# A change to a kernel

A Trainium2 kernel in raw Bass. Each change is traced through the code before it is run; then its result is given, and at the end why.

## The inputs

From the reference program:

~~~python
D_MODEL = 2048
BATCH = 1
SEQ = 256
DEPTH = 1
DEC_BATCH = 8
DEC_SEQ = 4
PAST_LEN = 2048
PAGE_SIZE = 128
ATT_HEADS = 8
KV_HEADS = 2
HEAD_DIM = 128
GROUP = ATT_HEADS // KV_HEADS
ROT_DIM = HEAD_DIM // 4
ROPE_THETA = 500000.0
IDX_HEADS = 16
IDX_DIM = 64
IDX_ROT_DIM = IDX_DIM // 4
IDX_SCALE = (IDX_HEADS ** -0.5) * (IDX_DIM ** -0.5)
TOPK_MAX = 256
Q_BLOCK = 128
SSM_WIDTH = 512
SSM_GROUP = 16
SSM_GROUPS = SSM_WIDTH // SSM_GROUP
SSM_STATE = 64
D_FF = 5504
CONV_W = 3
PLE_DIM = 256
EPS = 1e-6
ATT_Q_W = ATT_HEADS * HEAD_DIM
ATT_KV_W = KV_HEADS * HEAD_DIM
IDX_Q_W = IDX_HEADS * IDX_DIM
IN_SIZES = (ATT_Q_W, ATT_KV_W, ATT_KV_W, IDX_Q_W, IDX_DIM, IDX_HEADS, SSM_WIDTH, D_MODEL, D_MODEL)
IN_SPLITS = tuple(int(s) for s in np.cumsum(IN_SIZES)[:-1])
IN_WIDTH = int(sum(IN_SIZES))
kernel_name = "dsa_s5_gated_hybrid_step"
F32 = jnp.float32
~~~

The reference program's inputs, by name, type and shape:

~~~text
x_prompt: float32 [1, 256, 2048]
x_sample: float32 [8, 4, 2048]
cache_k: float32 [1, 160, 128, 2, 128]
cache_v: float32 [1, 160, 128, 2, 128]
cache_idx_k: float32 [1, 160, 128, 64]
state_ssm_re: float32 [1, 8, 32, 64]
state_ssm_im: float32 [1, 8, 32, 64]
state_conv: float32 [1, 8, 2, 11008]
page_table: int32 [8, 16]
p_prompt: float32 [1, 1, 256, 256]
p_sample: float32 [1, 8, 4, 256]
g_mix: float32 [1, 2048]
w_in: float32 [1, 2048, 7248]
g_q: float32 [1, 128]
g_k: float32 [1, 128]
ssm_a_re: float32 [1, 32, 64]
ssm_a_im: float32 [1, 32, 64]
ssm_log_dt: float32 [1, 32]
ssm_b_re: float32 [1, 32, 64, 16]
ssm_b_im: float32 [1, 32, 64, 16]
ssm_c_re: float32 [1, 32, 16, 64]
ssm_c_im: float32 [1, 32, 16, 64]
ssm_d: float32 [1, 512]
w_glu: float32 [1, 512, 512]
w_att_br: float32 [1, 1024, 2048]
w_ssm_br: float32 [1, 512, 2048]
w_o: float32 [1, 2048, 2048]
g_ffn: float32 [1, 2048]
w_up: float32 [1, 2048, 11008]
conv_w: float32 [1, 3, 11008]
conv_b: float32 [1, 11008]
w_down: float32 [1, 5504, 2048]
w_ple: float32 [1, 256, 2048]
g_ple: float32 [1, 2048]
g_pg: float32 [1, 2048]
w_pg: float32 [1, 2048, 2048]
~~~

## The kernel

This version passes the check below. Parts that the changes do not touch are left out, as marked.

~~~python
from contextlib import ExitStack
import numpy as np
import concourse.bass as bass
from concourse import mybir
from concourse.alu_op_type import AluOpType as ALU
ACT = mybir.ActivationFunctionType
F32 = mybir.dt.float32
F32R = mybir.dt.float32r
BF16 = mybir.dt.bfloat16
I32 = mybir.dt.int32
AX = mybir.AxisListType.X
P = 128
D = 2048
TP = 256
NB, TQ = 8, 4
TS = NB * TQ
NT = TP + TS
PAST = 2048
PAGE = 128
NPAGE = PAST // PAGE
KD = D // P
HEADS, KVH, HD = 8, 2, 128
GRP = HEADS // KVH
IH, IDIM = 16, 64
TOPK_P = min(256, TP // 4)
TOPK_S = min(256, (PAST + TQ) // 4)
G_SSM, C_SSM, N_SSM = 32, 16, 64
W_SSM = G_SSM * C_SSM
T16 = int(TP ** 0.5)
SPAIR = G_SSM // 2
FF = 5504
FT = FF // P
FG = 8
PLE = 256
EPS = 1e-6
SLOT = PAST // P
MASKED = -1.0e38
TAKEN = -3.0e38
OFF = -1.0e30
MAGIC = 12582912.0
C_Q, C_K, C_V, C_IQ, C_IK, C_U, C_GA = 0, 1024, 1280, 1536, 2560, 2640, 3152
EXT_S = 2 + TP
EXT = EXT_S + NB * (TQ + 2)
CONVN = EXT - 2
R_MIX, R_FFN, R_PG, R_PLE, R_DT, R_ARE, R_AIM, R_GQ, R_GK, R_D = 0, 16, 32, 48, 64, 80, 96, 112, 113, 114
R_ALL = R_D + W_SSM // P
TURN = 2 * np.pi
TURN_HI = 6.28125
TURN_LO = float(TURN - 6.28125)
UP_STEPS = 2 + 2 + 4 + 3 + 3
COARSE = 6144.0
HALF = 0.4999999
def constants():
    f = np.float32
    pos = np.concatenate([np.arange(TP), np.tile(PAST + np.arange(TQ), NB)]).astype(f)
    def rope(width, rot, heads):
# ... lines 57 to 67 left out
        return [np.tile(x, (heads, 1)).astype(f) for x in (cos, sin)] + [big.astype(f)]
# ... lines 69 to 78 left out
    cs = np.zeros((TS, TQ), f)
    off = np.zeros((TS, NB, TQ), f)
# ... lines 81 to 97 left out
                row = j2 * 64 + h * TQ + q
                hs[64 + h, row] = 1
                for b in range(NB):
                    wm[row, b, j2, b * TQ + q] = (IH ** -0.5) * (IDIM ** -0.5)
    c["c_heads"] = hs
    c["c_wmask"] = wm.reshape(P, 2 * NB, TS)
    times = np.tile(np.concatenate([np.arange(T16) * T16, np.arange(T16) + 1]), (P, 1))
    c["c_cols"] = np.concatenate([(np.arange(P) % 8)[:, None], np.full((P, 1), EPS), times], 1).astype(f)
    return c
class Steps:
    def __init__(self, eng, sem):
        self.eng, self.sem, self.n, self.off = eng, sem, 0, None
    def mark(self, ins):
        ins.then_inc(self.sem, 1)
        self.n += 1
        return self.n
    def wait(self):
        self.eng.wait_ge(self.sem, self.n if self.off is None else self.off + self.n)
    def link(self, ins):
        self.mark(ins)
        self.wait()
    def begin(self, i, per):
        self.base, self.per = self.n, per
        self.off = i * per
    def end(self, times):
        assert self.n - self.base == self.per, (self.n - self.base, self.per)
        self.off = None
        self.n = self.base + self.per * times
class Stream:
    SLOTS = 4
    def __init__(self):
        self.c, self.off = 0, None
        self.whole = 0
    def split(self, j=0):
        return self.count(j) - self.whole
    def slot(self, j=0):
        return (self.c + j) % self.SLOTS
    def landed(self, j=0):
        v = 16 * ((self.c + j) // self.SLOTS + 1)
        return v if self.off is None else self.off * (16 // self.SLOTS) + v
    def count(self, j=0):
        v = self.c + j + 1
        return v if self.off is None else self.off + v
    def begin(self, i, per):
        assert per % self.SLOTS == 0
        self.base, self.per, self.off = self.c, per, i * per
    def end(self, times):
        assert self.c - self.base == self.per
        self.off = None
        self.c = self.base + self.per * times
UNITS = {}
# ... lines 149 to 155 left out
U_ALL = _n
def bank(m):
    return 4 + m % 4
class Turns:
    def __init__(self):
        self.k = 0
    def next(self):
        self.k += 1
        return self.k - 1
class Pairs:
    def __init__(self):
        self.s, self.n, self.off = 0, [0, 0], None
    def before(self):
        v = self.n[self.s]
        return v if self.off is None else self.off + v
    def step(self):
        self.n[self.s] += 1
        self.s ^= 1
    def begin(self, i, per):
        self.base, self.per, self.off, self.s0 = list(self.n), per, i * per, self.s
    def end(self, times):
        assert self.s == self.s0 and all(x - y == self.per for x, y in zip(self.n, self.base))
        self.off, self.n = None, [x + self.per * times for x in self.base]
def build(nc, a, o):
    ctx = ExitStack()
    with ctx:
        def sb(name, shape, dt=F32):
            return ctx.enter_context(nc.sbuf_tensor(name, shape, dt))
        def sem(name):
            return ctx.enter_context(nc.semaphore(name))
        def both(name, n):
            with nc.sbuf_tensor(name, [P, n], F32) as plain:
                pass
            return plain, sb(name + "_r", [P, n], F32R)
        def area(x, lo, shape):
            n = int(np.prod(shape))
            names = "abcd"[:len(shape)]
            return x[:, lo:lo + n].rearrange(f"p ({' '.join(names)}) -> p {' '.join(names)}",
                                             **dict(zip(names, shape)))
# ... lines 195 to 219 left out
        x_saved = nc.dram_tensor("x_saved", (P, KD * NT), F32).ap()
        oT = sb("oT", [P, HEADS, NT])
# ... lines 222 to 231 left out
        cols = sb("cols", [P, R_ALL])
        convT = sb("convT", [P, 2 * FT, 20])
        tok = sb("tok", [P, 3, 512 + 80])
        sc = sb("sc", [P, 80])
        rstd = sb("rstd", [P, 2, NT])
        pidx = sb("pidx", [P, NB], I32)
        pidf = sb("pidf", [P, NB])
        pscore = sb("pscore", [P, 2, 2, TP])
        selb = sb("selb", [TS, PAST + TS], BF16)
        ident, turn_q, turn_i, ones = (mats[:, k, :] for k in range(4))
        ropes = area(fg, 0, (4, NT))
        cout = tok[:].rearrange("p a b -> p (a b)")[:, 0:36 * FT].rearrange("p (s f r) -> p s f r", s=2, f=FT)
        ps = ctx.enter_context(nc.psum_tensor("ps", [P, 8, 512], F32))
        landed = [sem(f"weights_landed{s}") for s in range(Stream.SLOTS)]
        used = sem("weights_used")
        out = [sem(f"products_out{s}") for s in range(2)]
        filled = sem("unit_filled")
        freed = [sem(f"unit_freed{s}") for s in range(4)]
        first_in = sem("first_constants_in")
        sined = sem("rotary_sine_part_ready")
        small_ready, trig_ready = sem("small_ready"), sem("trig_ready")
        consts_in, x_in, conv_in, small_in = sem("consts_in"), sem("x_in"), sem("conv_in"), sem("small_in")
        table_in, table_ready = sem("table_in"), sem("table_ready")
        idx_in = [sem(f"idx_keys_in{s}") for s in range(2)]
        x_ready = sem("x_transposed")
        squares, squares_used = sem("squares_ready"), sem("squares_used")
        rstd_ready = sem("root_ready")
        normed = sem("normed")
        a_out = sem("projections_out")
        head_normed, roped, tok_ready = sem("head_normed"), sem("roped"), sem("tok_ready")
        wb_ready = sem("indexer_weights_ready")
        relu_ready, relu_summed, relu_weighed = sem("relu_ready"), sem("relu_summed"), sem("relu_weighed")
        blk_scored, blk_out = sem("block_scored"), sem("block_out")
        pb_ready = sem("prompt_mask_ready")
        sb_ready = sem("sample_mask_ready")
        ssm_in, ssm_tabs = sem("ssm_in"), sem("ssm_tables_ready")
        trig_in, trig_out = sem("angles_ready"), sem("sines_ready")
        state_ready, state_used = sem("states_ready"), sem("states_used")
        y_ready, z_ready, glu_ready = sem("y_ready"), sem("z_ready"), sem("glu_ready")
        ssm_done, state_out = sem("ssm_done"), sem("state_rows_ready")
        p_max, p_exp, p_norm, p_turned = sem("p_max"), sem("p_exp"), sem("p_norm"), sem("p_turned")
        k_in, v_in = [sem(f"k_in{s}") for s in range(2)], [sem(f"v_in{s}") for s in range(2)]
        k_turned, s_scored, s_exp = sem("k_turned"), sem("s_scored"), sem("s_exp")
# ... lines 275 to 282 left out
        vec, sca = sem("vector_steps"), sem("scalar_steps")
# ... lines 284 to 295 left out
        def fill_wait(pe, m):
            if m >= 4:
                pe.wait_ge(freed[m % 4], m // 4)
        def col(r):
            return cols[:, r:r + 1]
        def rows(tt):
            return P if tt < 2 else TS
# ... lines 303 to 320 left out
        bus = area(fx, 2752, (2, NB, SPAIR, TQ))
# ... lines 322 to 331 left out
        trig = [area(fh, 1024 + k * 512, (2, TP)) for k in range(2)]
# ... lines 333 to 335 left out
        turned = area(fw, 0, (2, TP))
# ... lines 337 to 340 left out
        psc = [fw[:, 2560 + k * 256:2816 + k * 256] for k in range(2)]
# ... lines 342 to 366 left out
        C_GLU = 2 + 4 + 8 + 12 + 32
        w_in = a["w_in"][0]
        KC = KD // 2
        def load(sp, st, src, n):
            k = src.shape[0] // P
            if st.off is not None or st.c >= st.SLOTS:
                sp.wait_ge(used, st.count() - st.SLOTS)
            sp.dma_start(ring[:, st.slot(), 0:k * n].rearrange("p (k n) -> p k n", n=n),
                         src.rearrange("(k p) n -> p k n", p=P)).then_inc(landed[st.slot()], 16)
            st.c += 1
        def load_pair(sp, st, w, c0, width=256):
            for kc in range(2):
                load(sp, st, w[kc * KC * P:(kc + 1) * KC * P, bass.ds(c0, width)], width)
        def products(pe, st, pr, rhs, widths, chunks=2, kt=KC, norm=None):
            if pr.off is not None or pr.n[pr.s] > 0:
                pe.wait_ge(out[pr.s], pr.before())
            for kc in range(chunks):
                chunk(pe, st, [(2 * pr.s + n, width) for n, width in enumerate(widths)], rhs, kc * kt, kt,
                      kc == 0, kc == chunks - 1, norm)
            pr.step()
# ... lines 387 to 389 left out
            def tile(x, k, n, width):
                c = k * total + n * P
                return x[:, c:c + width]
# ... lines 393 to 408 left out
        def split_high(act, st, n=2048):
            act.wait_ge(landed[st.slot()], st.landed())
            if st.off is not None or st.c >= 2:
                act.wait_ge(used, st.count() - 2)
            nc.scalar.copy(highs[:, st.c % 2, 0:n], ring[:, st.slot(), 0:n]).then_inc(hi_ready, 1)
            st.c += 1
        def split_low(pool, st, n=2048):
            pool.wait_ge(hi_ready, st.split())
            nc.gpsimd.tensor_tensor(lows[:, st.slot(), 0:n], ring[:, st.slot(), 0:n], highs[:, st.c % 2, 0:n].bitcast(F32),
                                    ALU.subtract).then_inc(lo_ready, 1)
            st.c += 1
        def taken(eng, st, pr, chunks=2):
            s = pr.s
            eng.wait_ge(used, st.count(chunks - 1))
            st.c += chunks
            pr.step()
            return ps[:, 2 * s:2 * s + 2, 0:NT], out[s]
        def walk(st, pr, name):
            pairs, chunks = {"ikw": (1, 2), "u": (2, 2), "iq": (4, 2), "qkv": (6, 2), "gates": (16, 2),
                             "glu": (2, 1), "w_o": (8, 2)}[name]
            for _ in range(pairs):
                st.c += chunks
                pr.step()
        def conv_rows_out(eng, copy, n):
            m = UNITS["cout"] + n
            w = min(512, 2 * FF - n * 512)
            eng.wait_ge(filled, m + 1)
            if n >= 12:
                eng.wait_ge(c_stored[n // 2 % 6], 32 * (n // 2 // 6))
            copy(crow[n // 2 % 6][0:18, n % 2 * 512:n % 2 * 512 + w], ps[0:18, bank(m), 0:w]).then_inc(freed[m % 4], 1)
            eng.wait_ge(freed[m % 4], m // 4 + 1)
            eng.sem_inc(c_turned[n % 2], 1)
        block = ctx.enter_context(nc.Block())
        def ffn(eng, st, pr, up, down, more=()):
            counted = ((st, 48),) + (((pr, 16),) if pr else ()) + tuple(more)
            for j in range(FG):
# ... lines 445 to 527 left out
            def load_up(t):
                for half in range(2):
                    load(sp, st, a["w_up"][0][:, bass.ds(t * P + half * FF, P)], P)
            def load_down(t, k):
                for n in range(8):
                    load(sp, st, a["w_down"][0][bass.ds(t * P, k * P), n * 256:(n + 1) * 256], 256)
# ... lines 534 to 556 left out
        def _(pool):
            st, pl_, G = Stream(), Steps(pool, pool_steps), nc.gpsimd
            for b in range(NB):
                pool.dma_start(pidx[:, b:b + 1], a["page_table"][b].unsqueeze(1).unsqueeze(1).to_broadcast([NPAGE, 8, 1])).then_inc(table_in, 16)
            pool.wait_ge(table_ready, 1)
            rows16 = a["cache_idx_k"][0].rearrange("n (r j) d -> (n r) (j d)", j=SLOT)
            pool.wait_ge(filled, UNITS["conv"] + 4)
            def gather_idx(b):
                nc.gpsimd.indirect_dma_start(fw[:, b % 4 * 1024:(b % 4 + 1) * 1024], None, rows16,
                                             bass.IndirectOffsetOnAxis(ap=pidx[:, b:b + 1], axis=0)
                                             ).then_inc(idx_in[b // 4], 16)
# ... lines 568 to 593 left out
            def lows(n):
                for _ in range(n):
                    split_low(pool, st)
# ... lines 597 to 638 left out
            def gather_k(b):
                if b >= 2:
                    pool.wait_ge(k_used, b - 1)
                G.indirect_dma_start((fk, fh)[b % 2][:, 0:4096], None, rows_k,
                                     bass.IndirectOffsetOnAxis(ap=pidx[:, b:b + 1], axis=0)).then_inc(k_in[b % 2], 16)
            def gather_v(b):
                if b >= 2:
                    pool.wait_ge(pv_done, b - 1)
                if b % 4 == 1:
                    pool.wait_ge(s_scored, b // 4 + 1)
                G.indirect_dma_start(fr[:, b % 2 * 4096:(b % 2 + 1) * 4096], None, rows_v,
                                     bass.IndirectOffsetOnAxis(ap=pidx[:, b:b + 1], axis=0)).then_inc(v_in[b % 2], 16)
# ... lines 651 to 677 left out
        def _(act):
            st, pr, ahead = Stream(), Pairs(), Stream()
            sq = fo.rearrange("p (s n) -> p s n", s=2)
            def square_x(base, quarters=range(4)):
                for q in quarters:
                    if q >= 2:
                        act.wait_ge(squares_used, base + q - 1)
                    nc.scalar.activation(sq[:, q % 2, :], xT[:, 4 * q:4 * q + 4, :].rearrange("p k t -> p (k t)"),
                                         ACT.Square).then_inc(squares, 1)
            def root(m, x, width):
                act.wait_ge(filled, m + 1)
                nc.scalar.activation(x, ps[:, bank(m), 0:NT], ACT.Sqrt, bias=eps, scale=1.0 / width).then_inc(freed[m % 4], 1)
                act.wait_ge(freed[m % 4], m // 4 + 1)
                act.sem_inc(rstd_ready, 1)
            act.wait_ge(first_in, 32)
            def h_highs(nth, groups=range(4)):
                for q in groups:
                    act.wait_ge(h_tmp, nth * 4 + q + 1)
                    nc.scalar.copy(rh[:, q * 4 * NT:(q + 1) * 4 * NT], norm_tmp[:, q % 2, :]).then_inc(h_high, 1)
            act.wait_ge(x_ready, 12)
            square_x(0)
# ... lines 699 to 712 left out
            for j in range(12):
                if j < 10:
                    if j >= 4:
                        act.wait_ge(squares_used, 4 + j - 3)
                    nc.scalar.activation(oT[:, j % 4, :], qkvT[:, j, :], ACT.Square).then_inc(squares, 1)
                if j >= 2:
                    if j >= 6:
                        act.wait_ge(head_normed, j - 5)
                    root(UNITS["qkn"] + j - 2, oT[:, 4 + (j - 2) % 4, :], HD)
            def idx_keys(unit, b0):
                for n in range(8):
                    m = UNITS[unit] + n
                    act.wait_ge(filled, m + 1)
                    nc.scalar.copy(idxT[:, b0 + n // 2, n % 2 * 512:(n % 2 + 1) * 512], ps[:, bank(m), :]).then_inc(freed[m % 4], 1)
            idx_keys("idx", 0)
            act.wait_ge(squares_used, 14)
            for n in range(16 + 24):
# ... lines 730 to 736 left out
                elif n >= 20:
                    act.wait_ge(relu_weighed, n - 19)
                nc.scalar.activation(relu[:, n % 4, 0:w], ps[:, bank(m), 0:w], ACT.Relu).then_inc(freed[m % 4], 1)
                act.wait_ge(freed[m % 4], m // 4 + 1)
                act.sem_inc(relu_ready, 1)
            act.wait_ge(relu_weighed, 24)
# ... lines 743 to 747 left out
            def gate_pairs(i, last):
                for n in range(2):
                    if not (last and n):
                        for _ in range(2):
                            split_high(act, ahead)
                    src, free = taken(act, st, pr)
                    nc.scalar.activation(gates[:, bass.ds(i * 4 + 2 * n, 2), :], src, ACT.Sigmoid).then_inc(free, 1)
            with act.Fori(0, 7) as i:
                for x, per in ((ahead, 4), (st, 4), (pr, 1)):
                    x.begin(i, per)
                gate_pairs(i, False)
            for x in (ahead, st, pr):
                x.end(7)
            gate_pairs(7, True)
            assert ahead.c == st.c
            ahead.c += 2
            act.wait_ge(trig_in, 1)
            for k, (half, sign) in enumerate(((0, -1), (1, 1), (0, 1))):
                nc.scalar.activation(tables[:, k], angle[:, half], ACT.Sin, scale=sign * TURN).then_inc(trig_out, 1)
            U = UNITS["step"]
            scale = HD ** -0.5
            for i in range(16):
                act.wait_ge(p_max, i + 1)
                w = P * (i % 2 + 1)
                nc.scalar.activation(psc[i % 2][:, 0:w], psc[i % 2][:, 0:w], ACT.Exp, bias=sc[:, 2 + i % 2:3 + i % 2], scale=scale,
                                     accum_out=sc[:, 4 + i % 2:5 + i % 2]).then_inc(p_exp, 1)
                m = U + 6 * i + 3
                act.wait_ge(filled, m + 1)
                if i >= 2:
                    act.wait_ge(filled, U + 6 * (i - 2) + 5)
                nc.scalar.copy(ppt[i % 2][:, 0:w // P, :], ps[:, bank(m), 0:w].rearrange("p (k t) -> p k t", t=P)).then_inc(freed[m % 4], 1)
                act.wait_ge(freed[m % 4], m // 4 + 1)
                act.sem_inc(p_turned, 1)
            for q in range(4):
                act.wait_ge(y_ready, q + 1)
                nc.scalar.activation(uT[:, q, :], yt[:, q, :], ACT.Gelu_apprx_tanh).then_inc(z_ready, 1)
            for n in range(2):
                src, free = taken(act, st, pr, 1)
                nc.scalar.activation(sg[:, 2 * n:2 * n + 2, :], src, ACT.Sigmoid).then_inc(free, 1)
            act.wait_ge(glu_ready, 1)
            nc.scalar.copy(z_hi, uT).then_inc(z_high, 1)
            act.dma_start(fx[:, 0:8 * NT], x_saved[:, 0:8 * NT]).then_inc(x_back[0], 16)
            kk = Turns()
            def turn(dst, src):
                k = kk.next()
                if k % 2 == 0:
                    act.wait_ge(k_filled, k + 1)
                    nc.scalar.copy(dst, src(k % 2)).then_inc(k_freed[0], 1)
            for half in range(2):
                for b in range(4 * half, 4 * half + 4):
                    if b == 4:
                        act.wait_ge(pv_done, 4)
# ... lines 800 to 804 left out
                nc.scalar.activation(sp_[:, 0:PAST], ps[:, 4:8, :].rearrange("p k n -> p (k n)"), ACT.Exp, bias=sc[:, 11:12],
                                     scale=scale, accum_out=sc[:, 12:13]).then_inc(s_exp, 1)
                nc.scalar.activation(sp_[:, PAST:PAST + TS], ps[:, 3, 0:TS], ACT.Exp, bias=sc[:, 11:12],
                                     scale=scale, accum_out=sc[:, 13:14]).then_inc(s_exp, 1)
                for n in range(4):
                    turn(spT[:, 4 * n:4 * n + 4, :], lambda s: ps[:, s, :].rearrange("p (j n) -> p j n", j=4))
# ... lines 811 to 825 left out
            act.wait_ge(o_ready, 2)
            nc.scalar.copy(rh[:, 0:HEADS * NT], fo).then_inc(o_high, 1)
            for n in (2048, 1024):
                split_high(act, ahead, n)
            for n in range(8):
                for w in (2048, 1024) if n < 7 else (2048, 2048):
                    split_high(act, ahead, w)
                act.wait_ge(m_sum, n + 1)
                nc.scalar.copy(m_hi[:, 2 * n:2 * n + 2, :], gates[:, 2 * n:2 * n + 2, :]).then_inc(m_high, 1)
            act.wait_ge(merged, 8)
            act.dma_start(fx[:, 8 * NT:], x_saved[:, 8 * NT:]).then_inc(x_back[1], 16)
# ... lines 837 to 847 left out
            def up(t, g, j):
# ... lines 849 to 864 left out
                act.wait_ge(a_sum, t + 1)
                nc.scalar.copy(acts_hi[:, g, j, :], act_tmp[:, e, :]).then_inc(a_high, 1)
            def skip_down(t, g, k):
                last, small = k < FG, (FT - 5 * FG) * 256
                before_last = ahead.off is None and not last
                for n in range(8):
                    if not (last and n >= 6):
                        split_high(act, ahead, small if last or (before_last and n >= 6) else 2048)
                    st.c += 1
                    pr.step()
# ... lines 875 to 889 left out
            for q in range(4):
                h_highs(2, (q,))
                for n in (2 * q, 2 * q + 1):
                    s = pr.s
                    act.wait_ge(ple_filled, n + 1)
                    nc.scalar.copy(pl[:, 2 * n:2 * n + 2, :], ps[:, 2 * s:2 * s + 2, 0:NT]).then_inc(out[s], 1)
                    pr.step()
            for s in range(2):
# ... lines 898 to 907 left out
            def pg_pairs(i, last):
                for n in range(2):
                    if not (last and n):
                        for _ in range(2):
                            split_high(act, ahead)
                    src, free = taken(act, st, pr)
                    act.wait_ge(ple_ready, i * 2 + (1 + n))
                    nc.scalar.activation(sig[:, n, :, :], src, ACT.Sigmoid).then_inc(free, 1)
                    act.wait_ge(free, pr.n[pr.s ^ 1] + (0 if pr.off is None else i))
                    act.sem_inc(sig_ready, 1)
            with act.Fori(0, 3) as i:
# ... lines 919 to 925 left out
        def _(ve):
            st, pr = Stream(), Pairs()
            v = Steps(ve, vec)
            V = nc.vector
            def evac(m, dst, src):
                ve.wait_ge(filled, m + 1)
                V.tensor_copy(dst, src).then_inc(freed[m % 4], 1)
            def norm_x(nth, row, turn, low):
                ve.wait_ge(rstd_ready, nth)
                v.link(V.reciprocal(rstd[:, 0, :], rstd[:, 0, :]))
                for q in range(5):
# ... lines 937 to 943 left out
                    if q:
                        w = slice((q - 1) * 4 * NT, q * 4 * NT)
                        ve.wait_ge(h_high, 4 * turn + q)
                        V.tensor_tensor(low[:, w], norm_tmp[:, (q - 1) % 2, :], rh[:, w].bitcast(F32), ALU.subtract).then_inc(normed, 1)
            ve.wait_ge(small_in, 160)
            V.tensor_copy(small[R_DT:R_DT + SPAIR, :].rearrange("j (g n) -> j g n", g=2),
                          dt_raw.unsqueeze(2).to_broadcast([SPAIR, 2, N_SSM])).then_inc(small_ready, 1)
            m = UNITS["small"]
            evac(m, cols[:], ps[:, bank(m), 0:R_ALL])
            for n in range(12):
# ... lines 954 to 956 left out
                V.tensor_copy(xT[:, 4 * q:4 * q + 4, j * P:j * P + w],
                              ps[:, bank(m), 0:4 * w].rearrange("p (k t) -> p k t", k=4)).then_inc(freed[m % 4], 1)
                ve.wait_ge(freed[m % 4], m // 4 + 1)
                ve.sem_inc(x_ready, 1)
            ve.wait_ge(x_stored, 16)
# ... lines 962 to 995 left out
            for j in range(19):
                m, n, sin = UNITS["ropeq"] + j, P if j < 18 else IDIM, 1 if j < 10 else 3
                ve.wait_ge(filled, m + 1)
                if j >= 8:
                    ve.wait_ge(roped, j - 7)
                V.tensor_tensor(by_sine[0:n, j % 8, :], ps[0:n, bank(m), 0:NT], ropes[0:n, sin, :], ALU.mult).then_inc(freed[m % 4], 1)
                ve.wait_ge(freed[m % 4], m // 4 + 1)
                ve.sem_inc(sined, 1)
            ve.wait_ge(roped, 19)
# ... lines 1005 to 1015 left out
            for n in range(6):
                m, tt = UNITS["tok"] + n, n // 2
                w, lo, hi = rows(tt), (0, 512)[n % 2], (512, 592)[n % 2]
                evac(m, tok[0:w, tt, lo:hi], ps[0:w, bank(m), 0:hi - lo])
                ve.wait_ge(freed[m % 4], m // 4 + 1)
                ve.sem_inc(tok_ready, 1)
            m = UNITS["wb"]
            ve.wait_ge(filled, m + 1)
            V.tensor_tensor(wmask[:], ps[:, bank(m), 0:TS].unsqueeze(1).to_broadcast([P, 2 * NB, TS]), wmask[:],
                            ALU.mult).then_inc(freed[m % 4], 1)
            ve.wait_ge(freed[m % 4], m // 4 + 1)
            ve.sem_inc(wb_ready, 1)
            for tt in range(2):
# ... lines 1029 to 1052 left out
            def q_(k):
                return ssm0[:, k, :]
            are, aim = cols[:, R_ARE:R_ARE + SPAIR], cols[:, R_AIM:R_AIM + SPAIR]
            def tt(d, x, y, op):
                v.link(V.tensor_tensor(d, x, y, op))
# ... lines 1058 to 1093 left out
            def top(src, dst, k):
                for r in range(k // 8):
                    v.link(V.max(m8[0:src.shape[0]], src if r == 0 else dst))
                    v.link(V.match_replace(dst, m8[0:src.shape[0]], src if r == 0 else dst, TAKEN))
# ... lines 1098 to 1131 left out
            for n in range(2):
# ... lines 1133 to 1140 left out
                            v.mark(V.tensor_scalar(cl[p_, j0:j0 + 4, ri, g * 16:g * 16 + 16], src[p_, q, ri, :, g, :],
                                                   -1.0 if ri else 1.0, None, ALU.mult))
                v.wait()
                ve.sem_inc(freed[m % 4], 1)
            m = UNITS["ini"]
            for k in range(2):
                evac(m + k, fw[:, 2048 + k * P:2048 + (k + 1) * P], ps[:, bank(m + k), 0:P])
                ve.wait_ge(freed[(m + k) % 4], (m + k) // 4 + 1)
            ve.sem_inc(ssm_tabs, 1)
            U = UNITS["step"]
            def scores(i):
                m = U + 6 * i - 4 if i else UNITS["first"]
                w, t, k = P * (i % 2 + 1), i % 2, i % 2
                ve.wait_ge(filled, m + 1)
                if i >= 2:
                    ve.wait_ge(p_turned, i - 1)
                V.tensor_tensor_reduce(psc[k][:, 0:w], ps[:, bank(m), 0:w], pscore[:, t, 1, 0:w], 1.0, -3.0e38, ALU.add, ALU.max,
                                       accum_out=sc[:, k:k + 1]).then_inc(freed[m % 4], 1)
                ve.wait_ge(freed[m % 4], m // 4 + 1)
                V.tensor_scalar(sc[:, 2 + k:3 + k], sc[:, k:k + 1], -(HD ** -0.5), None, ALU.mult).then_inc(p_max, 1)
            def keep(i):
                m = U + 6 * i + 4
                evac(m, oT[:, i // 2, i % 2 * P:(i % 2 + 1) * P], ps[:, bank(m), 0:P])
            def normalize(i):
                k, w = i % 2, P * (i % 2 + 1)
                ve.wait_ge(p_exp, i + 1)
                v.link(V.reciprocal(sc[:, 6 + k:7 + k], sc[:, 4 + k:5 + k]))
                V.tensor_scalar(psc[k][:, 0:w], psc[k][:, 0:w], sc[:, 6 + k:7 + k], None, ALU.mult).then_inc(p_norm, 1)
            scores(0)
            by_cos, by_sin = rot
            for j in range(SPAIR):
                if j:
                    keep(j - 1)
                normalize(j)
                if j < 15:
                    scores(j + 1)
                mr = UNITS["step"] + 6 * j
                ve.wait_ge(filled, mr + 2)
                ve.wait_ge(trig_ready, j + 1)
                cs, sn = (trig[j % 2][:, k, :].unsqueeze(1).to_broadcast([P, 2, TP]) for k in range(2))
                both_ = ps[:, bank(mr):bank(mr) + 2, :]
                v.mark(V.tensor_tensor(by_cos, both_[:, :, 0:TP], cs, ALU.mult))
                v.mark(V.tensor_tensor(by_sin, both_[:, :, 0:TP], sn, ALU.mult))
                v.mark(V.tensor_copy(bus[:, :, :, j, :], both_[:, :, TP:NT].rearrange("p r (b t) -> p r b t", b=NB)))
                v.wait()
                for m in (mr, mr + 1):
                    ve.sem_inc(freed[m % 4], 1)
                v.mark(V.tensor_tensor(turned[:, 0], by_cos[:, 0], by_sin[:, 1], ALU.add))
                v.link(V.tensor_tensor(turned[:, 1], by_cos[:, 1], by_sin[:, 0], ALU.subtract))
                mag = ssmv[:, 3, j:j + 1].to_broadcast([P, TP])
                for k in range(2):
                    v.mark(V.tensor_tensor_scan(by_cos[:, k], mag, turned[:, k], 0.0, ALU.mult, ALU.add))
                v.wait()
                if j >= 2:
                    ve.wait_ge(state_used, j - 1)
                S = states[j % 2]
                v.mark(V.tensor_tensor(by_sin, by_cos, sn, ALU.mult))
                v.link(V.tensor_tensor(turned, by_cos, cs, ALU.mult))
                v.mark(V.tensor_tensor(S[:, 0], turned[:, 0], by_sin[:, 1], ALU.subtract))
                v.link(V.tensor_tensor(S[:, 1], turned[:, 1], by_sin[:, 0], ALU.add))
                ve.sem_inc(state_ready, 1)
                v.mark(V.tensor_copy(ssmv[:, 20:22, j:j + 1], S[:, :, TP - 1:TP]))
            v.wait()
            keep(15)
            assert UNITS["step"] % 2 == 0
            by_re, by_im = area(fw, 1536, (2, NB, SPAIR)), area(fw, 1792, (2, NB, SPAIR))
            both_ab = [x.unsqueeze(1).to_broadcast([P, 2, NB, SPAIR]) for x in (ssmv[:, 14, :].unsqueeze(1), ssmv[:, 15, :].unsqueeze(1))]
            for t in range(TQ):
                prev = ini if t == 0 else sst[:, :, :, :, t - 1]
                v.mark(V.tensor_tensor(by_re, both_ab[0], prev, ALU.mult))
                v.link(V.tensor_tensor(by_im, both_ab[1], prev, ALU.mult))
                v.mark(V.tensor_tensor(by_re[:, 0], by_re[:, 0], by_im[:, 1], ALU.subtract))
                v.link(V.tensor_tensor(by_re[:, 1], by_re[:, 1], by_im[:, 0], ALU.add))
                v.link(V.tensor_tensor(sst[:, :, :, :, t], by_re, bus[:, :, :, :, t], ALU.add))
            ve.sem_inc(samples_ready, 1)
            for q in range(4):
                ve.wait_ge(state_used, 16 + 4 * (q + 1))
                if q == 0:
                    ve.wait_ge(trig_ready, SPAIR)
                V.scalar_tensor_tensor(yt[:, q, :], uT[:, q, :], col(R_D + q), ps[:, q, 0:NT], ALU.mult, ALU.add).then_inc(y_ready, 1)
            m = UNITS["fin"]
            evac(m, rows_out[0:2 * SPAIR, 0, :], ps[0:2 * SPAIR, bank(m), 0:P])
            ve.wait_ge(freed[m % 4], m // 4 + 1)
            ve.sem_inc(state_out, 1)
            evac(m + 1, rows_out[:, 1:3, :], ps[:, bank(m + 1), 0:256].rearrange("p (r n) -> p r n", r=2))
            ve.wait_ge(freed[(m + 1) % 4], (m + 1) // 4 + 1)
            ve.sem_inc(state_out, 1)
            for n in range(2):
# ... lines 1229 to 1234 left out
            ve.wait_ge(z_high, 1)
            V.tensor_tensor(z_lo, uT, z_hi.bitcast(F32), ALU.subtract).then_inc(z_split, 1)
            v.link(V.memset(fi[:, 0:2048], 0.0))
            for b in range(NB):
# ... lines 1239 to 1245 left out
            def turn(dst, src):
                k = kk.next()
                if k % 2:
                    ve.wait_ge(k_filled, k + 1)
                    V.tensor_copy(dst, src(k % 2)).then_inc(k_freed[1], 1)
            ve.wait_ge(state_stored, 64)
            for half in range(2):
# ... lines 1253 to 1268 left out
                for n in range(4):
                    w = slice(512 * n, 512 * n + 512 if n < 3 else PAST + TS)
                    V.tensor_scalar(sp_[:, w], sp_[:, w], sc[:, 15:16], None, ALU.mult).then_inc(s_norm, 1)
                for n in range(4):
                    turn(spT[:, 4 * n:4 * n + 4, :], lambda s: ps[:, s, :].rearrange("p (j n) -> p j n", j=4))
                turn(spN, lambda s: ps[0:TS, s, 0:P])
                def spread(b):
                    t0 = TP + b * TQ
                    k = kk.next()
                    if k % 2:
                        ve.wait_ge(k_filled, k + 1)
                        for g in range(2):
                            ins = V.tensor_copy(oT[:, g * 4:g * 4 + 4, t0:t0 + TQ],
                                                ps[:, 1, g * 48:g * 48 + 16].rearrange("p (r t) -> p r t", t=TQ))
                        ins.then_inc(k_freed[1], 1)
# ... lines 1284 to 1293 left out
            ve.wait_ge(o_high, 1)
            V.tensor_tensor(o_lo, oT[:], o_hi.bitcast(F32), ALU.subtract).then_inc(o_split, 1)
            for n in range(8):
                s = n % 2
# ... lines 1298 to 1304 left out
                k = slice(2 * n, 2 * n + 2)
                V.tensor_tensor(m_lo[:, k, :], t0, m_hi[:, k, :].bitcast(F32), ALU.subtract).then_inc(merged, 1)
                st.c += 2
            for half in range(2):
# ... lines 1309 to 1361 left out
            def down(t, g, k):
                for n in range(8):
                    src, free = taken(ve, st, pr, 1)
                    x = xT[:, 2 * n:2 * n + 2, :]
                    V.tensor_tensor(x, x, src, ALU.add).then_inc(free, 1)
# ... lines 1367 to 1372 left out
            for n in range(2):
                m = UNITS["pt"] + n
                evac(m, pT[:, n, :], ps[:, bank(m), 0:NT])
                ve.wait_ge(freed[m % 4], m // 4 + 1)
                ve.sem_inc(ple_ready_p, 1)
            st.c += 2
# ... lines 1379 to 1395 left out
            for n in range(12):
# ... lines 1397 to 1400 left out
                evac(m, yrow[0:w, j % 2, q * 512:(q + 1) * 512], ps[0:w, bank(m), :])
                ve.wait_ge(freed[m % 4], m // 4 + 1)
                ve.sem_inc(y_turned, 1)
        @block.tensor
        def _(pe):
            st, pr = Stream(), Pairs()
            T = nc.tensor
            def square_sum(m, base):
                fill_wait(pe, m)
                for q in range(4):
                    pe.wait_ge(squares, base + q + 1)
                    for k in range(4):
                        mm = T.matmul(ps[:, bank(m), 0:NT], ones, fo[:, (q % 2) * 1152 + k * NT:(q % 2) * 1152 + (k + 1) * NT],
                                      start=(q == k == 0), stop=(q == k == 3))
                    if q < 3:
                        mm.then_inc(squares_used, 1)
                mm.then_inc(filled, 1)
                pe.wait_ge(filled, m + 1)
                pe.sem_inc(squares_used, 1)
# ... lines 1420 to 1456 left out
            for j in range(10):
                m = UNITS["qkn"] + j
                fill_wait(pe, m)
                pe.wait_ge(squares, 4 + j + 1)
                T.matmul(ps[:, bank(m), 0:NT], ones, oT[:, j % 4, :], start=True, stop=True).then_inc(filled, 1)
                pe.wait_ge(filled, m + 1)
                pe.sem_inc(squares_used, 1)
# ... lines 1464 to 1490 left out
            def idx_keys(unit, b0):
                for n in range(8):
                    m, b, jh = UNITS[unit] + n, n // 2, n % 2
                    fill_wait(pe, m)
                    if n == 0:
                        pe.wait_ge(idx_in[b0 // 4], 64)
                    for k in range(4):
                        mm = T.transpose(ps[:, bank(m), k * P:(k + 1) * P], idx_raw[:, b, 4 * jh + k, :], ident)
                    mm.then_inc(filled, 1)
# ... lines 1500 to 1512 left out
            def weigh(n):
                blk, b = n // NB, n % NB
                w = 512 if blk < 2 else TQ
                pe.wait_ge(relu_ready, 16 + n + 1)
                T.matmul(ps[0:2 * TS, blk, 0:w], wheads[:, b, :], relu[:, n % 4, 0:w], start=(b == 0),
                         stop=(b == NB - 1)).then_inc(relu_weighed, 1)
                if b == NB - 1:
                    pe.wait_ge(relu_weighed, n + 1)
                    pe.sem_inc(blk_scored, 1)
# ... lines 1522 to 1559 left out
            def c_states(j, src, t0, n):
                q, g = j // 4, 32 * (j % 4)
                for r in range(2):
                    mm = T.matmul(ps[g:g + 32, q, t0:t0 + n], cl[:, j, r, :], src(r), start=(r == 0), stop=(r == 1))
                mm.then_inc(state_used, 1)
            U = UNITS["step"]
            def scores(i, m):
                h, t = i // 2, i % 2
                fill_wait(pe, m)
                T.matmul(ps[:, bank(m), 0:P * (t + 1)], qkvT[:, h, t * P:(t + 1) * P], qkvT[:, 8 + h // GRP, 0:P * (t + 1)],
                         start=True, stop=True).then_inc(filled, 1)
            def idle_unit(m):
                fill_wait(pe, m)
                pe.wait_ge(filled, m)
                pe.sem_inc(filled, 1)
                pe.sem_inc(freed[m % 4], 1)
# ... lines 1576 to 1578 left out
            for i in range(16):
# ... lines 1580 to 1592 left out
                fill_wait(pe, m + 3)
                pe.wait_ge(p_norm, i + 1)
                for k in range(t + 1):
                    mm = T.transpose(ps[:, bank(m + 3), k * P:(k + 1) * P], psc[i % 2][:, k * P:(k + 1) * P], ident)
# ... lines 1597 to 1631 left out
            def turn():
                k = kk.next()
                if k >= 2:
                    pe.wait_ge(k_freed[k % 2], k // 2)
                return k % 2
            pe.wait_ge(qz_ready, 1)
            for m in range(UNITS["norm1"] - 4, UNITS["norm1"]):
                pe.wait_ge(freed[m % 4], m // 4 + 1)
            for half in range(2):
                if half:
# ... lines 1642 to 1649 left out
                def score(u):
                    b, g, n = u // 8, u // 4 % 2, u % 4
                    last = u % 32 >= 28
                    s = (turn0 + u % 32) % 2
                    pe.wait_ge(k_freed[s], (turn0 + u % 32) // 2 + 1)
                    mm = T.matmul(ps[:, 4 + n, :], qz[:, b, g, :], kT[:, g, n * 512:n * 512 + 512], start=False,
                                  stop=last, skip_group_check=True)
                    if n == 3:
                        mm = T.matmul(ps[:, 3, 0:TS], qz[:, b, g, :], qkvT[:, 8 + g, TP:NT], start=False,
                                      stop=last, skip_group_check=True)
                    mm.then_inc(s_free, 1)
# ... lines 1661 to 1690 left out
                def turn_rows(b):
                    s = turn()
                    pe.wait_ge(os_ready, b + 1)
                    for g in range(2):
                        mm = T.transpose(ps[:, s, g * 32:g * 32 + 32], os_[b % 2][:, g * P:(g + 1) * P], ident[0:TS, 0:TS])
                    mm.then_inc(k_filled, 1)
# ... lines 1697 to 1726 left out
            def up(t, g, j):
                if pr.off is not None or pr.n[pr.s] > 0:
                    pe.wait_ge(out[pr.s], pr.before())
                for half in range(2):
                    chunk(pe, st, [(2 * pr.s + half, P)], (h_hi, h_lo), 0, KD, True, True,
                          1 if pr.off is None and g == j == half == 0 else None)
                pr.step()
            def down(t, g, k):
                pe.wait_ge(act_ready, t + k)
                for n in range(8):
                    products(pe, st, pr, (acts_hi[:, g], acts_lo[:, g]), [P, P], 1, k)
# ... lines 1738 to 1788 left out
INPUTS = ["x_prompt", "x_sample", "cache_k", "cache_v", "cache_idx_k", "state_ssm_re", "state_ssm_im", "state_conv",
# ... lines 1790 to 1792 left out
OUTPUTS = [("y_prompt", (TP, D), (1, TP, D)), ("y_sample", (TS, D), (NB, TQ, D)),
# ... lines 1794 to 1801 left out
def kernel(**inputs):
# ... lines 1803 to 1806 left out
    for name, x in [(n, np.ascontiguousarray(inputs[n])) for n in INPUTS] + sorted(constants().items()):
        arrays[f"in_{name}"] = x
        a[name] = nc.dram_tensor(f"in_{name}", x.shape, mybir.dt.from_np(x.dtype), kind="ExternalInput").ap()
    for name, shape, _ in OUTPUTS:
        o[name] = nc.dram_tensor(f"out_{name}", shape, F32, kind="ExternalOutput").ap()
# ... lines 1812 to 1815 left out
~~~

## The check

Each version is built for the chip and then run in the instruction-level simulator with its race detector on. The run must end, and the outputs must be finite and agree with the reference within bounds. A version can fail by a data race, a semaphore race, a deadlock, NaN or inf, wrong values, a read of memory that it has not written, or a refusal by the build. The simulator fills memory that was never written with NaN and refuses most reads of bytes that still belong to an earlier tile.

## Change 1, to the kernel above

~~~diff
--- before.py
+++ after.py
@@ -113,6 +113,9 @@
         return self.n
     def wait(self):
         self.eng.wait_ge(self.sem, self.n if self.off is None else self.off + self.n)
+    def upto(self, n):
+        assert self.off is None
+        self.eng.wait_ge(self.sem, n)
     def link(self, ins):
         self.mark(ins)
         self.wait()
@@ -247,6 +250,7 @@
         out = [sem(f"products_out{s}") for s in range(2)]
         filled = sem("unit_filled")
         freed = [sem(f"unit_freed{s}") for s in range(4)]
+        bus_out, rotated = sem("samples_input_taken"), sem("input_rotated")
         first_in = sem("first_constants_in")
         sined = sem("rotary_sine_part_ready")
         small_ready, trig_ready = sem("small_ready"), sem("trig_ready")
@@ -766,11 +770,24 @@
                 nc.scalar.activation(tables[:, k], angle[:, half], ACT.Sin, scale=sign * TURN).then_inc(trig_out, 1)
             U = UNITS["step"]
             scale = HD ** -0.5
+            def keep(i):
+                m = U + 6 * i + 4
+                act.wait_ge(filled, m + 1)
+                nc.scalar.copy(oT[:, i // 2, i % 2 * P:(i % 2 + 1) * P], ps[:, bank(m), 0:P]).then_inc(freed[m % 4], 1)
             for i in range(16):
                 act.wait_ge(p_max, i + 1)
                 w = P * (i % 2 + 1)
                 nc.scalar.activation(psc[i % 2][:, 0:w], psc[i % 2][:, 0:w], ACT.Exp, bias=sc[:, 2 + i % 2:3 + i % 2], scale=scale,
                                      accum_out=sc[:, 4 + i % 2:5 + i % 2]).then_inc(p_exp, 1)
+                if i:
+                    keep(i - 1)
+                m = U + 6 * i
+                act.wait_ge(rotated, i + 1)
+                nc.scalar.copy(bus[:, :, :, i, :], ps[:, bank(m):bank(m) + 2, TP:NT].rearrange("p r (b t) -> p r b t", b=NB)
+                               ).then_inc(bus_out, 1)
+                act.wait_ge(bus_out, i + 1)
+                for x in (m, m + 1):
+                    act.sem_inc(freed[x % 4], 1)
                 m = U + 6 * i + 3
                 act.wait_ge(filled, m + 1)
                 if i >= 2:
@@ -778,6 +795,7 @@
                 nc.scalar.copy(ppt[i % 2][:, 0:w // P, :], ps[:, bank(m), 0:w].rearrange("p (k t) -> p k t", t=P)).then_inc(freed[m % 4], 1)
                 act.wait_ge(freed[m % 4], m // 4 + 1)
                 act.sem_inc(p_turned, 1)
+            keep(15)
             for q in range(4):
                 act.wait_ge(y_ready, q + 1)
                 nc.scalar.activation(uT[:, q, :], yt[:, q, :], ACT.Gelu_apprx_tanh).then_inc(z_ready, 1)
@@ -1156,37 +1174,33 @@
                     ve.wait_ge(p_turned, i - 1)
                 V.tensor_tensor_reduce(psc[k][:, 0:w], ps[:, bank(m), 0:w], pscore[:, t, 1, 0:w], 1.0, -3.0e38, ALU.add, ALU.max,
                                        accum_out=sc[:, k:k + 1]).then_inc(freed[m % 4], 1)
+                return m
+            def limit(m, k):
                 ve.wait_ge(freed[m % 4], m // 4 + 1)
                 V.tensor_scalar(sc[:, 2 + k:3 + k], sc[:, k:k + 1], -(HD ** -0.5), None, ALU.mult).then_inc(p_max, 1)
-            def keep(i):
-                m = U + 6 * i + 4
-                evac(m, oT[:, i // 2, i % 2 * P:(i % 2 + 1) * P], ps[:, bank(m), 0:P])
-            def normalize(i):
-                k, w = i % 2, P * (i % 2 + 1)
-                ve.wait_ge(p_exp, i + 1)
-                v.link(V.reciprocal(sc[:, 6 + k:7 + k], sc[:, 4 + k:5 + k]))
-                V.tensor_scalar(psc[k][:, 0:w], psc[k][:, 0:w], sc[:, 6 + k:7 + k], None, ALU.mult).then_inc(p_norm, 1)
-            scores(0)
+            limit(scores(0), 0)
             by_cos, by_sin = rot
             for j in range(SPAIR):
-                if j:
-                    keep(j - 1)
-                normalize(j)
-                if j < 15:
-                    scores(j + 1)
                 mr = UNITS["step"] + 6 * j
+                k, w = j % 2, P * (j % 2 + 1)
+                cs, sn = (trig[k][:, x, :].unsqueeze(1).to_broadcast([P, 2, TP]) for x in range(2))
+                both_ = ps[:, bank(mr):bank(mr) + 2, 0:TP]
+                ve.wait_ge(p_exp, j + 1)
+                inverse = v.mark(V.reciprocal(sc[:, 6 + k:7 + k], sc[:, 4 + k:5 + k]))
                 ve.wait_ge(filled, mr + 2)
                 ve.wait_ge(trig_ready, j + 1)
-                cs, sn = (trig[j % 2][:, k, :].unsqueeze(1).to_broadcast([P, 2, TP]) for k in range(2))
-                both_ = ps[:, bank(mr):bank(mr) + 2, :]
-                v.mark(V.tensor_tensor(by_cos, both_[:, :, 0:TP], cs, ALU.mult))
-                v.mark(V.tensor_tensor(by_sin, both_[:, :, 0:TP], sn, ALU.mult))
-                v.mark(V.tensor_copy(bus[:, :, :, j, :], both_[:, :, TP:NT].rearrange("p r (b t) -> p r b t", b=NB)))
+                v.mark(V.tensor_tensor(by_cos, both_, cs, ALU.mult))
+                v.upto(inverse)
+                V.tensor_scalar(psc[k][:, 0:w], psc[k][:, 0:w], sc[:, 6 + k:7 + k], None, ALU.mult).then_inc(p_norm, 1)
+                products_ = v.mark(V.tensor_tensor(by_sin, both_, sn, ALU.mult))
+                m = scores(j + 1) if j < 15 else None
+                v.upto(products_)
+                ve.sem_inc(rotated, 1)
+                v.mark(V.tensor_tensor(turned[:, 0], by_cos[:, 0], by_sin[:, 1], ALU.add))
+                v.mark(V.tensor_tensor(turned[:, 1], by_cos[:, 1], by_sin[:, 0], ALU.subtract))
+                if j < 15:
+                    limit(m, (j + 1) % 2)
                 v.wait()
-                for m in (mr, mr + 1):
-                    ve.sem_inc(freed[m % 4], 1)
-                v.mark(V.tensor_tensor(turned[:, 0], by_cos[:, 0], by_sin[:, 1], ALU.add))
-                v.link(V.tensor_tensor(turned[:, 1], by_cos[:, 1], by_sin[:, 0], ALU.subtract))
                 mag = ssmv[:, 3, j:j + 1].to_broadcast([P, TP])
                 for k in range(2):
                     v.mark(V.tensor_tensor_scan(by_cos[:, k], mag, turned[:, k], 0.0, ALU.mult, ALU.add))
@@ -1201,10 +1215,10 @@
                 ve.sem_inc(state_ready, 1)
                 v.mark(V.tensor_copy(ssmv[:, 20:22, j:j + 1], S[:, :, TP - 1:TP]))
             v.wait()
-            keep(15)
             assert UNITS["step"] % 2 == 0
             by_re, by_im = area(fw, 1536, (2, NB, SPAIR)), area(fw, 1792, (2, NB, SPAIR))
             both_ab = [x.unsqueeze(1).to_broadcast([P, 2, NB, SPAIR]) for x in (ssmv[:, 14, :].unsqueeze(1), ssmv[:, 15, :].unsqueeze(1))]
+            ve.wait_ge(bus_out, 16)
             for t in range(TQ):
                 prev = ini if t == 0 else sst[:, :, :, :, t - 1]
                 v.mark(V.tensor_tensor(by_re, both_ab[0], prev, ALU.mult))
~~~

### Trace

1. The diff, hunk by hunk.
- `Steps.upto(n)`: waits for the step semaphore to reach a given mark.
- New semaphores `bus_out`, `rotated`.
- Scalar: new `keep(i)` copies bank(U+6i+4) to `oT` and increments `freed`. In the loop, `keep(i-1)` follows the Exp, then a wait on `rotated`, the `bus` copy from banks of units U+6i and U+6i+1, a `bus_out` wait, and two `freed` increments.
- Scalar: `keep(15)` after the loop.
- Vector: `scores` is split into `scores` and `limit`; `keep`, `normalize`, the `bus` copy and two `freed` increments leave; the order becomes reciprocal, `by_cos`, normalising multiply, `by_sin`, `scores(j+1)`, `rotated`, `turned`, `limit`.
- Vector: `keep(15)` removed, `ve.wait_ge(bus_out, 16)` added.

2. Unit layout. With m = U+6i: m and m+1 hold the rotation input, m+2 the scores of i+1 (`U + 6*(i+1) - 4`), m+3 the transposes, m+4 the product that `keep` drains; m+5 has no printed consumer, and `idle_unit` is the printed filler. U is even; take U = 0. Trip 0 uses banks 4, 5, 6, 7, 4, 5. Trip 1 uses 6, 7, 4, 5, 6, 7. Trip 15 (m = 90) starts at bank 6. The TensorE loop body (lines 1580 to 1592, 1597 to 1631) is largely left out.

3. Can the new order deadlock? `filled` is counted in unit order. `fill_wait` for unit m needs unit m-4 freed.
- Vector trip j needs `p_exp >= j+1`, `filled >= mr+2`, `trig_ready`. Previously `p_norm` came before these last two waits. Units mr and mr+1 precede the printed `pe.wait_ge(p_norm, i + 1)` of unit m+3, so TensorE fills them without `p_norm`.
- Fill of mr needs mr-4 (scores j, freed by vector in trip j-1). Fill of mr+1 needs mr-3 (transposes j-1, freed by the scalar `ppt` copy of trip j-1).
- `scores(j+1)` needs `filled >= mr+3`; fill of mr+2 needs mr-2, the unit of `keep(j-1)`. Scalar runs `keep(j-1)` after Exp j and before `wait_ge(rotated, j + 1)`. It needs `p_max >= j+1` (vector trip j-1) and `filled >= mr-1`. Neither depends on `rotated` j+1.
- `scores(j+1)` also needs `p_turned >= j`, given at the end of scalar trip j-1.
- Scalar trip j then waits `filled >= mr+4`: unit mr+3 needs idle unit mr-1 and `p_norm` j+1, issued before `rotated`.
- Unit mr+4 needs mr freed, which scalar does before the `ppt` copy.
- Trip 15: no `scores`; `keep(15)` needs `filled >= 95`, following `ppt` copy 15. The wait for `bus_out` 16 is met in scalar trip 15.
No cycle appears among the printed waits; the producer of `trig_ready` is left out.

4. Does each `freed` slot still receive one increment per unit, in unit order? Unit m is freed only after it was filled, and fill of m+4 waits for `freed[m % 4] >= (m+4)//4`. With U = 0, slot 0: unit 0 (scalar, after `bus_out`), unit 4 (`keep(0)`), unit 8 (vector `scores(2)`), unit 12 (scalar). Each waits on its own `filled` value, or on `rotated`, which follows `filled >= mr+2`. The chain is serial, so every wait value has one increment that meets it. `limit` waits `freed >= m//4 + 1` for the scores unit; the next increment on that slot belongs to unit m+4, whose fill needs this one.

5. Scalar `bus` copy: is the PSUM read ordered? Vector waits `filled >= mr+2`, reads both banks twice, `v.upto(products_)`, then `ve.sem_inc(rotated, 1)`. The marks: `inverse` = n+1, `by_cos` = n+2, `products_` = n+3, so reaching n+3 needs all three complete. Scalar's read therefore follows the fill and both vector reads, and no two engines share these banks. The banks are released after `act.wait_ge(bus_out, i + 1)`. `scores(j+1)` may be in flight on bank(mr+2), a third bank; TensorE may write bank(mr+3), the fourth. The operand shapes are the 4-D patterns of the removed vector copy, fp32, PSUM to SBUF, and ScalarE reads PSUM. `rotated` and `bus_out` count 1 to 16, each wait value is exact. `rotated` j+2 needs `p_exp >= j+2`, issued after scalar passed its wait for j+1.

6. `bus` readers and earlier users. The read `bus[:, :, :, :, t]` follows `ve.wait_ge(bus_out, 16)`. `bus` lies in `fx` at 2752; the scalar write follows `rotated`, hence everything vector had waited on up to that trip's same point as the old copy. Closed by that wait.

7. `keep(i-1)` on scalar: bank conflict? It reads bank(mr-2) = bank(mr+2), after `filled >= mr-1`. The previous reader of that bank is the `bus` copy of trip i-1, completed at `bus_out`. The next writer, unit mr+2, waits on `freed`, incremented on the copy's completion. The write to `oT[:, i//2, ...]` meets earlier scalar writes, Square and `root` among them; these two ended before `squares_used >= 14` and `root`'s own `freed` wait. Vector's earlier users of `oT` precede `p_max`, which scalar waits for first.

8. Is `oT` complete before vector reads it? The printed reader is `V.tensor_tensor(o_lo, oT[:], ...)` after `ve.wait_ge(o_high, 1)`. Even before the change `evac` carried only a `freed` increment. `keep(15)` frees unit U+94; a later fill on that slot needs `freed` from `keep(15)`. TensorE also waits `freed` for the four units before `norm1` ahead of the sample attention, whose `k_filled` vector and scalar wait on. Earlier `keep` copies chain the same way. Scalar's read of `fo` follows `o_ready`, downstream of that.

9. Same-engine hazards on vector. The Trainium skill, "VectorE: DVE Perf Modes", states that a same-engine read after write needs a semaphore.
- Reciprocal to multiply: `v.upto(inverse)`.
- `sc[:, k]` accumulator to `limit`: the `freed` wait.
- `turned` reads `by_cos`, `by_sin`: `v.upto(products_)`.
- Scans read `turned`, overwrite `by_cos`: `v.wait()` covers both marks.
- Trip j+1 writes `by_cos`, `by_sin`: the last `v.link` of trip j counts all marks so far.
- The trailing `ssmv` copy is mark n; `upto(n+1)` needs it too.
- `sc[:, 6+k]` rewritten at j+2: the multiply j completed (`p_norm`, transposes, `p_turned`, `scores(j+2)`).
- `psc[(j+1)%2]` overwritten by `scores(j+1)` after `p_turned >= j`, so transposes j-1 are done.
- `limit` writes `sc[:, 2+k]` for j+1 after `p_exp >= j+1`, covering Exp j-1.
- Exp j+2 writes `sc[:, 4+k]` after `p_max` j+3, later than `upto(inverse)` of trip j.
`v.off` is None in this Python loop, so the assert holds. The name `k` is reused by the scan loop but reset each trip.

10. Weighing. No printed line gives a race, cycle or changed value; the arithmetic is unchanged. The riskiest new access is the scalar read of the two banks that vector also reads, closed by `v.upto(products_)` before `ve.sem_inc(rotated, 1)`. Remaining doubt lies in the omitted TensorE and `trig_ready` lines. The forecast is a pass.

Verdict before the run: it passes the check (chance of passing: 80 in 100).

### Result

The version passed the check.

## Why change 1 passed

A near version failed with a data race:

~~~text
PsumBankConflict: PSUM bank conflict (core 0): DVE READ(ps) and the earlier Activation READ(ps) both use PSUM bank 6, partitions 0-31, and nothing orders them: the earlier instruction is Activation instruction #167 and engine DVE is only synchronized with Activation instructions through #166.
Prior Instruction I-1840 : ACT TensorCopy wait:S[unit_filled]>=120 out=[dt.float32@x_set+2752:[[4608, 128], [64, 16], [1, 4]]] in=[dt.float32@ps_set+3328:[[4096, 128], [512, 2], [1, 32]]]  update:S[samples_input_taken]++1
[cut]
~~~

From that version to this one:

~~~diff
--- before.py
+++ after.py
@@ -251,5 +251,5 @@
         filled = sem("unit_filled")
         freed = [sem(f"unit_freed{s}") for s in range(4)]
-        bus_out = sem("samples_input_taken")
+        bus_out, rotated = sem("samples_input_taken"), sem("input_rotated")
         first_in = sem("first_constants_in")
         sined = sem("rotary_sine_part_ready")
@@ -780,10 +780,13 @@
                 nc.scalar.activation(psc[i % 2][:, 0:w], psc[i % 2][:, 0:w], ACT.Exp, bias=sc[:, 2 + i % 2:3 + i % 2], scale=scale,
                                      accum_out=sc[:, 4 + i % 2:5 + i % 2]).then_inc(p_exp, 1)
+                if i:
+                    keep(i - 1)
                 m = U + 6 * i
-                act.wait_ge(filled, m + 2)
+                act.wait_ge(rotated, i + 1)
                 nc.scalar.copy(bus[:, :, :, i, :], ps[:, bank(m):bank(m) + 2, TP:NT].rearrange("p r (b t) -> p r b t", b=NB)
                                ).then_inc(bus_out, 1)
-                if i:
-                    keep(i - 1)
+                act.wait_ge(bus_out, i + 1)
+                for x in (m, m + 1):
+                    act.sem_inc(freed[x % 4], 1)
                 m = U + 6 * i + 3
                 act.wait_ge(filled, m + 1)
@@ -1193,9 +1196,7 @@
                 m = scores(j + 1) if j < 15 else None
                 v.upto(products_)
+                ve.sem_inc(rotated, 1)
                 v.mark(V.tensor_tensor(turned[:, 0], by_cos[:, 0], by_sin[:, 1], ALU.add))
                 v.mark(V.tensor_tensor(turned[:, 1], by_cos[:, 1], by_sin[:, 0], ALU.subtract))
-                ve.wait_ge(bus_out, j + 1)
-                for x in (mr, mr + 1):
-                    ve.sem_inc(freed[x % 4], 1)
                 if j < 15:
                     limit(m, (j + 1) % 2)
@@ -1218,4 +1219,5 @@
             by_re, by_im = area(fw, 1536, (2, NB, SPAIR)), area(fw, 1792, (2, NB, SPAIR))
             both_ab = [x.unsqueeze(1).to_broadcast([P, 2, NB, SPAIR]) for x in (ssmv[:, 14, :].unsqueeze(1), ssmv[:, 15, :].unsqueeze(1))]
+            ve.wait_ge(bus_out, 16)
             for t in range(TQ):
                 prev = ini if t == 0 else sst[:, :, :, :, t - 1]
~~~

The most fragile place is the pair of PSUM banks `bank(m):bank(m) + 2`. VectorE reads their columns `0:TP` for `by_cos` and `by_sin`, and ScalarE now reads columns `TP:NT` for `bus`.

The rule comes from the Trainium skill, "PSUM — Partial Sum Buffer": two engines on one bank and quadrant collide, read against read and at disjoint columns included. The message agrees.

In the near version the copy waited only on `act.wait_ge(filled, m + 2)`, the same value VectorE waits for. I-1840 shows `unit_filled>=120`, so m = 118 and the bank is 4 + 118 % 4 = 6. Its source offset 3328 is 6 × 512 + 256, and destination 2752 makes it trip 0. The DVE read is not printed and is likely the `by_cos` product. VectorE was ordered only through Activation #166, likely the Exp behind `p_exp`, and `ve.wait_ge(bus_out, j + 1)` came after both products.

Here `v.upto(products_)` precedes `ve.sem_inc(rotated, 1)`, and the copy waits on `act.wait_ge(rotated, i + 1)`. The banks are released only after `act.wait_ge(bus_out, i + 1)`.

`keep(i - 1)` must stand before the `rotated` wait. `scores(j + 1)` precedes that increment and needs the bank that `keep` frees, so the other order would close a cycle (not run).

On a chip. No chip run of this version is shown, and a pass in the simulator leaves that open.

The trace in hindsight. Step 5 decided it, naming `v.upto(products_)` before `ve.sem_inc(rotated, 1)`, the very ordering the near version lacked. Step 3 checked the position of `keep(j-1)`.

Step 2 assumed "take U = 0". The message gives U = 118, so trip 0 uses banks 6, 7, 4, 5, 6, 7, and `keep(15)` waits for 213. The argument uses only offsets from U, so it stands.

Step 3 rested on the left-out TensorE loop and the producer of `trig_ready`. Steps 7 and 8 rested on left-out users of `oT` and on `o_ready`. The run settles those doubts for the simulator only.

To carry over. When part of a PSUM evacuation moves to a second engine, check that its read is ordered against the first engine's reads of the same bank, not only against the fill; disjoint columns give no protection. Then check that the new wait does not stand in front of a release that its signaller needs.
